# A change to a kernel

A Trainium2 kernel in raw Bass. Each change is traced through the code before it is run; then its result is given, and at the end why.

## The inputs

From the reference program:

~~~python
D_MODEL = 1024
BATCH = 1
SEQ = 256
DEPTH = 1
HEAD_DIM = 64
SCALE = HEAD_DIM ** -0.5
NSA_HEADS = 8
NSA_GROUPS = 2
NSA_HPG = NSA_HEADS // NSA_GROUPS
CMP_LEN = 32
CMP_STRIDE = 16
CMP_HIDDEN = 128
SEL_BLOCK = 64
SEL_TOPN = 8
WINDOW = 256
WIN_QBLOCK = 128
MOBA_HEADS = 4
MOBA_BLOCK = 256
MOBA_TOPK = 3
MEM_LEN = 256
MEM_HEADS = 4
GATHER_QCHUNK = 32
N_BRANCHES = 3
D_FF = -(-8 * D_MODEL // (3 * 256)) * 256
REL_BUCKETS = 32
REL_MAX_DIST = 128
N_BIAS_HEADS = NSA_HEADS + MOBA_HEADS
RMS_EPS = 1e-6
NEG_INF = -1e30
FORCE_SCORE = 1e4
NSA_Q_W = NSA_HEADS * HEAD_DIM
NSA_KV_W = NSA_GROUPS * HEAD_DIM
NSA_GATE_W = NSA_HEADS * 3
MOBA_W = MOBA_HEADS * HEAD_DIM
MEM_W = MEM_HEADS * HEAD_DIM
SPLIT_SIZES = (NSA_Q_W,) + (NSA_KV_W,) * 6 + (NSA_GATE_W,) + (MOBA_W,) * 3 + (MEM_W,) + (D_MODEL,) * N_BRANCHES
IN_WIDTH = sum(SPLIT_SIZES)
kernel_name = 'hybrid_nsa_moba_memory_block'
_drawn_inputs = setup_inputs
def setup_inputs(seed: int = 0) -> dict:
    key = jax.random.key(seed)
    ks = jax.random.split(key, 24)
    def nrm(k, shape, scale):
        return jax.random.normal(k, shape, jnp.float32) * scale
    def gain(k):
        return 1.0 + 0.05 * jax.random.normal(k, (DEPTH, D_MODEL), jnp.float32)
    return {
        'x': nrm(ks[0], (BATCH, SEQ, D_MODEL), 1.0),
        'mem': nrm(ks[1], (BATCH, MEM_LEN, D_MODEL), 1.0),
        'rel_bias': nrm(ks[2], (REL_BUCKETS, N_BIAS_HEADS), 0.1),
        'pre_mix_g': gain(ks[3]),
        'mem_norm_g': gain(ks[4]),
        'post_mix_g': gain(ks[5]),
        'w_in': nrm(ks[6], (DEPTH, D_MODEL, IN_WIDTH), D_MODEL ** -0.5),
        'cmp_pos_k': nrm(ks[7], (DEPTH, CMP_LEN, HEAD_DIM), 0.02),
        'cmp_w1_k': nrm(ks[8], (DEPTH, CMP_LEN * HEAD_DIM, CMP_HIDDEN), (CMP_LEN * HEAD_DIM) ** -0.5),
        'cmp_w2_k': nrm(ks[9], (DEPTH, CMP_HIDDEN, HEAD_DIM), CMP_HIDDEN ** -0.5),
        'cmp_pos_v': nrm(ks[10], (DEPTH, CMP_LEN, HEAD_DIM), 0.02),
        'cmp_w1_v': nrm(ks[11], (DEPTH, CMP_LEN * HEAD_DIM, CMP_HIDDEN), (CMP_LEN * HEAD_DIM) ** -0.5),
        'cmp_w2_v': nrm(ks[12], (DEPTH, CMP_HIDDEN, HEAD_DIM), CMP_HIDDEN ** -0.5),
        'w_mem_kv': nrm(ks[13], (DEPTH, D_MODEL, 2 * MEM_W), D_MODEL ** -0.5),
        'w_nsa_o': nrm(ks[14], (DEPTH, NSA_Q_W, D_MODEL), NSA_Q_W ** -0.5),
        'w_moba_o': nrm(ks[15], (DEPTH, MOBA_W, D_MODEL), MOBA_W ** -0.5),
        'w_mem_o': nrm(ks[16], (DEPTH, MEM_W, D_MODEL), MEM_W ** -0.5),
        'w_mix_out': nrm(ks[17], (DEPTH, D_MODEL, D_MODEL), D_MODEL ** -0.5),
        'pre_ffn_g': gain(ks[18]),
        'post_ffn_g': gain(ks[19]),
        'w_ffn_gate': nrm(ks[20], (DEPTH, D_MODEL, D_FF), D_MODEL ** -0.5),
        'w_ffn_up': nrm(ks[21], (DEPTH, D_MODEL, D_FF), D_MODEL ** -0.5),
        'w_ffn_down': nrm(ks[22], (DEPTH, D_FF, D_MODEL), D_FF ** -0.5),
    }
def setup_inputs(seed=0):
    import zlib
    import numpy as np
    out = dict(_drawn_inputs(seed))
    spreads = {}
    factors = {'mem_norm_g': 2.885, 'cmp_pos_k': 64.0, 'cmp_pos_v': 14.984, 'rel_bias': 3.505}
    for name, (base, spread) in spreads.items():
        noise = np.random.default_rng([zlib.crc32(name.encode()), seed]).standard_normal(out[name].shape)
        drawn = base * np.exp(spread * noise) if base else spread * noise
        out[name] = __import__('jax').numpy.asarray(drawn.astype(out[name].dtype))
    for name, factor in factors.items():
        out[name] = (out[name] * factor).astype(out[name].dtype)
    return out
~~~

## The kernel

This version passes the check below. Parts that the changes do not touch are left out, as marked.

~~~python
from contextlib import ExitStack
import concourse.bass as bass
from concourse import mybir
F32 = mybir.dt.float32
F32R = mybir.dt.float32r
ALU = mybir.AluOpType
ACT = mybir.ActivationFunctionType
AX = mybir.AxisListType.X
P = 128
SEQ = 256
TILES = SEQ // P
D = 1024
KD = D // P
HD = 64
SCALE = HD ** -0.5
NSA_H, GROUPS, HPG = 8, 2, 4
# ... lines 17 to 23 left out
KF = D_FF // P
# ... lines 25 to 29 left out
SLICE = 512
ATT_TAIL = ATT_W - 4 * SLICE
RAW, SUBS = 4, 4
AHEAD = SUBS - 1
B_ATT, B_MEMKV, B_TAIL, B_GATE, B_MOBA, B_MEM, B_GATE_NSA, B_NSA, B_MIX, B_GU, B_DOWN = 0, 4, 5, 6, 10, 12, 14, 16, 18, 20, 31
GU_BLOCKS, GU_W = 11, 256
U_GU, U_DOWN = 32, 54
UNITS = U_DOWN + 2 * KF // 4
V_GATE, V_MOBA, V_MEM, V_GATE_NSA, V_NSA, V_MIX, V_GU, V_DOWN = 24, 40, 42, 44, 52, 56, 2 * U_GU, 2 * U_DOWN
# ... lines 39 to 41 left out
QK_BATCHES = [("compress", 0), ("q", Q_NSA), ("q", Q_NSA + 2), ("k", K_SEL), ("q", Q_MOBA), ("k", K_MOBA), ("k", K_MEM), ("q", Q_MEM)]
QK_COMPRESS, QK_LAST = 0, 7
G_W, MASK_W = 384, 127
G_ROOM = 64
# ... lines 46 to 56 left out
                jobs.append((kind, h, Q_NSA + i, keys, h))
    return jobs
def ends_group(job):
    return job % 4 == 3
# ... lines 61 to 66 stand in the diff
    jobs = job_plan()
    xf = a["x"][0].rearrange("(t p) d -> p t d", p=P)
    memf = a["mem"][0].rearrange("(t p) d -> p t d", p=P)
    gxt, memt = a["gx"], a["memt"].rearrange("(k p) n -> p k n", p=P)
# ... lines 71 to 76 left out
    with ExitStack() as ctx:
        def sb(name, shape, dt=F32, stack=ctx):
            return stack.enter_context(nc.sbuf_tensor(name, shape, dt))
        def psum(name, shape):
            return ctx.enter_context(nc.psum_tensor(name, shape, F32))
        def sem(name):
            return ctx.enter_context(nc.semaphore(name))
# ... lines 84 to 95 stand in the diff
        eps = sb("eps", [P, 1])
        ssq = sb("ssq", [P, 8, TILES])
        part = sb("part", [P, 2, 2, TILES])
        rstd = sb("rstd", [P, 8, TILES])
        small = sb("small", [P, 48])
        with ExitStack() as s:
            memh = sb("memh", [P, KD, SEQ], F32R, s)
            with ExitStack() as early:
                memt0 = sb("memt0", [P, KD, SEQ], F32, early)
            meml = sb("meml", [P, KD, SEQ], F32R, s)
# ... lines 106 to 111 left out
        late = ExitStack()
# ... lines 113 to 147 left out
            jst = sb("jst", [P, 5, JOBS, TILES], F32, s)
        with late:
            ah = sb("ah", [P, KF, SEQ], F32R, late)
# ... lines 151 to 158 stand in the diff
        sbank = psum("sbank", [P, 2, 512])
        ptb = psum("ptb", [P, 512])
        ob = psum("ob", [P, 512])
        quad = [sbank[:, 0], sbank[:, 1], ptb[:], ob[:]]
        loaded = [sem(f"loaded{i}") for i in range(RAW)]
        hi_done = sem("hi_done")
        lo_done = sem("lo_done")
        mm_done = sem("mm_done")
        acc0_done = sem("acc0_done")
        ev = [sem("ev0"), sem("ev1")]
        xd, xsd, memd, memtd = sem("xd"), sem("xsd"), sem("memd"), sem("memtd")
        xtd = [sem(f"xtd{i}") for i in range(5)]
        constd = sem("constd")
        sub0d, sub2d = [sem(f"sub0d{i}") for i in range(2)], sem("sub2d")
        posd, biasd, cmpd, gpostd = sem("posd"), sem("biasd"), sem("cmpd"), sem("gpostd")
        grow_done, g_stored, tb_d = sem("grow_done"), sem("g_stored"), sem("tb_d")
        out_d = sem("out_d")
        zeroed = sem("zeroed")
        dve_c = sem("dve_c")
        ssq_done, root_done, rstd_done = sem("ssq_done"), sem("root_done"), sem("rstd_done")
        tp_done, th_done, tl_done = sem("tp_done"), sem("th_done"), sem("tl_done")
        eps_set, bias_row = sem("eps_set"), sem("bias_row")
        xh_done, xl_done, memh_done, meml_done = sem("xh_done"), sem("xl_done"), sem("memh_done"), sem("meml_done")
        tbc_done = sem("tbc_done")
        qk_pe, qk_ev = sem("qk_pe"), [sem("qk_ev0"), sem("qk_ev1")]
        cmp_pos, cmp_g, cmp_pe, cmp_dve, cmp_act = sem("cmp_pos"), sem("cmp_g"), sem("cmp_pe"), sem("cmp_dve"), sem("cmp_act")
        s_done, x_done, e_done, r_done, p_done = (sem("s_done"), sem("x_done"), sem("e_done"), sem("r_done"),
                                                  sem("p_done"))
        t_done, te_done, pv_done = sem("t_done"), sem("te_done"), sem("pv_done")
        oh_done, ol_done = sem("oh_done"), sem("ol_done")
# ... lines 189 to 197 stand in the diff
            return c - SLICE if c >= SLICE else 3 * SLICE + c
        def prob_cols(kind, t):
            if kind == "mem":
                return 256 * t, 256 * t + 256
            return (0, 128) if t == 0 else (128, 384)
        def turned_pairs(beta):
            kind, first = QK_BATCHES[beta]
            return (qt if kind == "q" else kt)[:, first:first + 2, :]
        def qk_bank(beta):
            bank = ob[:] if beta == QK_LAST else sbank[:, beta % 2]
            return bank.rearrange("p (a n) -> p a n", a=2)
        def compress_bank(kv):
            return (sbank[:, 0], ptb[:])[kv][:, 0:SEQ]
# ... lines 211 to 213 left out
        def half_rows(side):
            return slice(HD * side, HD * side + HD)
        def pair_queries(dst, src):
            return (dst.rearrange("p (i g d) -> p g i d", g=GROUPS, i=HPG),
# ... lines 218 to 242 stand in the diff
                else:
                    load.then_inc(loaded[1], 32)
            plain(2, w_in, 0, SLICE)
            plain(3, w_in, 4, SLICE)
            sp.dma_start(x0[:], xf).then_inc(xd, 16)
            def projection(b):
                w, c, width = (w_memkv, 0, SLICE) if b == B_MEMKV else \
                    (w_in, SLICE * min(b, B_MEMKV), ATT_TAIL if b == B_TAIL else SLICE)
                for half in range(2):
                    plain(2 * b + half, w, 4 * half, c, width)
            projection(2)
            sp.wait_ge(grow_done, 2)
            sp.dma_start(g_scratch, grow[:]).then_inc(g_stored, 16)
            sp.dma_start(memt0[:], memt).then_inc(memtd, 16)
            projection(3)
            sp.dma_start(mems[:], memf).then_inc(memd, 16)
            projection(B_MEMKV)
            sp.wait_ge(g_stored, 16)
            sp.dma_start(tb[:], bass.AP(g_scratch.tensor, 0, [[1, P], [G_W, BIAS_H], [1, SEQ]])).then_inc(tb_d, 16)
            projection(B_TAIL)
            u = 2 * B_GATE
            for gate_blocks, weights in (((2, 3, 4, 5), (w_moba, w_mem)), ((0, 1), ())):
# ... lines 265 to 268 left out
                for w in weights:
                    unit(u, u % RAW, [(raw[:, u % RAW, 2 * n:2 * n + 2, :], w[:, :, SLICE * n:SLICE * n + SLICE])
# ... lines 271 to 275 left out
            for n in range(2):
                for half in range(2):
                    plain(u, w_mix, 4 * half, SLICE * n)
                    u += 1
            def gate_up(i, j):
                for half in range(2):
                    u, slot = U_GU + 2 * i + half, (2 * j + half) % RAW
# ... lines 283 to 292 stand in the diff
                for c in (0, 2):
                    n, k = divmod(4 * j + c, KF)
                    cut.append((raw[:, u % RAW, c:c + 2, :], w_down[:, k:k + 2, SLICE * n:SLICE * n + SLICE]))
                unit(u, u % RAW, cut)
            for t in range(TILES):
                for n in range(2):
                    c = slice(SLICE * n, SLICE * n + SLICE)
                    sp.wait_ge(fin_done[n], t + 1)
                    sp.dma_start(outf[:, t, c], xs[:, t, c]).then_inc(out_d, 16)
            sp.wait_ge(out_d, 16 * 4)
        @block.gpsimd
        def _(pool):
# ... lines 305 to 313 left out
            pool.wait_ge(mm_done, 4)
# ... lines 315 to 323 left out
            for t, seen in ((0, 7), (1, NCMP)):
                src = tb[:, 0:NSA_H, 96 + P * t:97 + P * t]
# ... lines 326 to 330 left out
            for n, (kind, *_r) in enumerate(jobs):
                pool.wait_ge(r_done, n + 1)
                for t in range(TILES):
                    lo, hi = prob_cols(kind, t)
                    ins = nc.gpsimd.tensor_scalar(sx[:, n % 2, lo:hi], sx[:, n % 2, lo:hi], jst[:, 4, n, t:t + 1], 1.0,
                                                  ALU.mult, ALU.mult)
# ... lines 337 to 339 left out
            nc.gpsimd.dma_start(gpost[:], bass.AP(a["post_mix_g"].tensor, 0, [[0, P], [1, D]])).then_inc(gpostd, 16)
            for t in range(TILES):
                pool.wait_ge(ev[t], B_MIX + 2)
# ... lines 343 to 359 stand in the diff
                elif k in (4, 5):
                    act.wait_ge(sub2d, 16)
                else:
                    act.wait_ge(loaded[k // 4], 32)
                nc.scalar.activation(wh[:, k // 2, k % 2], raw[:, k // 4, k % 4], ACT.Copy).then_inc(hi_done, 1)
# ... lines 365 to 372 stand in the diff
                    act.wait_ge(acc0_done, b + 1)
                else:
                    act.wait_ge(mm_done, v_last + 1)
            def round_hi(r, j):
                act.wait_ge(tp_done, 4 * (r - 2) + j + 1)
                bank = quad[j]
                if r == 3:
                    t, k0 = j // 2, 4 * (j % 2)
                    for kk in range(4):
                        g = 2 * KD + k0 + kk
                        ins = nc.scalar.activation(xh[:, k0 + kk, P * t:P * t + P], bank[:, P * kk:P * kk + P], ACT.Copy,
                                                   scale=gcol[:, g:g + 1])
# ... lines 385 to 390 left out
            def x_hi(k):
                act.wait_ge(xtd[k if k < 2 else 1 + k // 2], 16)
                nc.scalar.activation(xh[:, k], xt0[:, k], ACT.Copy, scale=gcol[:, KD + k:KD + k + 1]).then_inc(xh_done, 1)
            def mem_hi(k):
                nc.scalar.activation(memh[:, k], memt0[:, k], ACT.Copy, scale=gcol[:, k:k + 1]).then_inc(memh_done, 1)
            def roots(i, t0=0, t1=TILES):
                nc.scalar.activation(small[:, 2 * i + t0:2 * i + t1], ssq[:, i, t0:t1], ACT.Sqrt, bias=eps[:],
                                     scale=1.0 / D).then_inc(root_done, 1)
# ... lines 399 to 402 left out
            def squares_of(i, src, t):
                nc.scalar.activation(src[:, t], src[:, t], ACT.Square, accum_out=ssq[:, i, t:t + 1]).then_inc(ssq_done, 1)
# ... lines 405 to 410 left out
            def evac_cols(b):
                v_last = 4 * b + 3
                hi_to(v_last + AHEAD)
                act.wait_ge(rstd_done, 2 if b >= B_MEMKV else 1)
                wait_block(b, 0, v_last)
                if b == B_MEMKV:
                    dst, i, w = kvm[:, 0, :], 0, SLICE
                else:
                    w, c = width(v_last), pat_col(SLICE * min(b, B_MEMKV))
                    dst, i = pat[:, 0, c:c + w], 1
                src = acc[:, b % 2, 0, 0:w]
                if b == B_ATT:
                    dst, src = pair_queries(dst, src)
# ... lines 424 to 428 left out
            def compress_input(kv):
                bank = compress_bank(kv)
                for g in range(GROUPS):
                    for jj in range(2):
                        src = bank[HD * g:HD * g + HD, jj:jj + 1]
# ... lines 434 to 466 left out
            nc.scalar.activation(gsig[:], pat[:, :, pat_col(C_GN):pat_col(C_GN) + 3 * NSA_H], ACT.Tanh,
                    scale=0.5).then_inc(cmp_act, 1)
# ... lines 469 to 476 left out
            def evac_gate(b, v_last):
                for t in range(TILES):
# ... lines 479 to 481 left out
                    nc.scalar.activation(gates[:, t, c:c + SLICE], acc[:, b % 2, t], ACT.Tanh,
                                         scale=rstd[:, 4, t:t + 1]).then_inc(ev[t], 1)
            def evac_pt(n):
# ... lines 485 to 487 left out
                nc.scalar.activation(turned[n % 6], ptb[:].rearrange("p (t q) -> p t q", t=2), ACT.Copy).then_inc(te_done, 1)
            def evac_o(n):
                if ends_group(n):
                    p, count = group_output(n)
                    act.wait_ge(pv_done, n // 4 + 1)
                    nc.scalar.activation(oh[:, p:p + count, :], ob[:, 0:256 * count].rearrange("p (a n) -> p a n", a=count),
                                         ACT.Copy).then_inc(oh_done, 1)
            for n in range(JOBS + 2):
                hi_to(V_GATE + n + AHEAD)
                if n == CMP_SLOT:
                    act.wait_ge(t_done, CMP_SLOT)
                    nc.scalar.activation(pct[:], ptb[:], ACT.Copy).then_inc(te_done, 1)
                if n < JOBS:
                    kind = jobs[n][0]
                    act.wait_ge(x_done, n + 1)
                    src = sbank if kind == "mem" else sx
                    if n >= 2:
                        act.wait_ge(t_done, t_count(n - 2))
                    for t in range(TILES):
                        lo, hic = prob_cols(kind, t)
# ... lines 508 to 521 left out
            hi_to(V_NSA - 1 + AHEAD)
            evac_gate(B_GATE_NSA + 1, V_NSA - 1)
            hi_to(V_NSA + 2 + AHEAD)
            for j in range(2):
                round_hi(2, j)
            hi_to(V_MIX + AHEAD)
            for j in range(2, 4):
                round_hi(2, j)
            nc.scalar.preload_act_table(ACT.Sqrt)
            def squares(i, n, t, b, v_last):
# ... lines 532 to 538 stand in the diff
                squares(0, 0, t, B_MIX, V_MIX + 3)
            hi_to(V_MIX + 7)
            squares(0, 1, 0, B_MIX + 1, V_MIX + 7)
            act.wait_ge(sum_done, 1)
            roots(2, 0, 1)
            hi_to(V_GU + 1)
            round_hi(3, 0)
            hi_to(V_GU + 2)
# ... lines 547 to 550 left out
            hi_to(V_GU + 3)
            for j in (2, 3):
                round_hi(3, j)
            hi_to(V_GU + AHEAD + 3)
            for n in range(2):
                act.wait_ge(x1_done[n], 2)
            for t in range(TILES):
                nc.scalar.activation(yb[:, t], xs[:, t], ACT.Square, accum_out=ssq[:, 3, t:t + 1]).then_inc(ssq_done, 1)
            act.wait_ge(ssq_done, 6)
# ... lines 560 to 594 stand in the diff
                hi_to(v_last + AHEAD)
                for t in range(TILES):
                    squares(1, n, t, B_DOWN + n, v_last)
                    if n:
                        act.wait_ge(sum_done, 3 + t)
                        roots(4, t, t + 1)
# ... lines 601 to 611 stand in the diff
                                        ALU.subtract).then_inc(lo_done, 1)
# ... lines 613 to 619 stand in the diff
                chain[0] += 1
                ins.then_inc(dve_c, 1)
                dve.wait_ge(dve_c, chain[0])
            def wait_block(b, t, v_last):
                if t == 0:
                    dve.wait_ge(acc0_done, b + 1)
                else:
                    dve.wait_ge(mm_done, v_last + 1)
            def round_lo(r, j):
                dve.wait_ge(th_done, 4 * (r - 2) + j + 1)
                bank = quad[j]
                if r == 3:
                    t, k0 = j // 2, 4 * (j % 2)
                    for kk in range(4):
# ... lines 634 to 644 left out
            def x_lo(k):
                dve.wait_ge(xh_done, k + 1)
                nc.vector.scalar_tensor_tensor(xl[:, k], xt0[:, k], gcol[:, KD + k:KD + k + 1], xh[:, k].bitcast(F32),
                                               ALU.mult, ALU.subtract).then_inc(xl_done, 1)
            def mem_lo(k):
                dve.wait_ge(memh_done, k + 1)
                nc.vector.scalar_tensor_tensor(meml[:, k], memt0[:, k], gcol[:, k:k + 1], memh[:, k].bitcast(F32),
                                               ALU.mult, ALU.subtract).then_inc(meml_done, 1)
            nc.vector.memset(eps[:], EPS).then_inc(eps_set, 1)
            def reciprocals(i, slot):
                nc.vector.reciprocal(rstd[:, slot, :], small[:, 2 * i:2 * i + 2]).then_inc(rstd_done, 1)
# ... lines 656 to 660 left out
            nc.vector.tensor_scalar(grow[:, MASK_W:MASK_W + SEQ], ob[0:BIAS_H, 0:SEQ], 1.0 / SCALE, None,
                                    ALU.mult).then_inc(grow_done, 1)
            nc.vector.memset(grow[:, 0:MASK_W], MASKED / SCALE)
            nc.vector.memset(grow[:, MASK_W + SEQ:G_W], 0.0).then_inc(grow_done, 1)
# ... lines 665 to 674 left out
            def evac_cols(b):
# ... lines 676 to 678 left out
                if b == B_MEMKV:
                    dst, i, w = kvm[:, 1, :], 0, SLICE
                else:
                    w, c = width(v_last), pat_col(SLICE * min(b, B_MEMKV))
                    dst, i = pat[:, 1, c:c + w], 1
                src = acc[:, b % 2, 1, 0:w]
                if b == B_ATT:
                    dst, src = pair_queries(dst, src)
                nc.vector.tensor_scalar(dst, src, rstd[:, i, 1:2], None, ALU.mult).then_inc(ev[1], 1)
            def compress_input_v():
                bank = compress_bank(1)
                dve.wait_ge(qk_pe, QK_COMPRESS + 1)
                for g in range(GROUPS):
                    for jj in range(2):
                        src = bank[HD * g:HD * g + HD, jj:jj + 1]
# ... lines 694 to 783 left out
            for n in range(JOBS + 2):
                if n < JOBS:
# ... lines 786 to 789 left out
                    else:
                        if n >= 2:
                            dve.wait_ge(t_done, t_count(n - 2))
                        for t in range(TILES):
                            c0, c1 = prob_cols(kind, t)
                            nc.vector.tensor_tensor(sx[:, n % 2, c0:c1], sbank[:, n % 2, c0:c1], tb[:, bh, c1 - c0 - 1::-1],
                                    ALU.add).then_inc(dve_c, 1)
# ... lines 797 to 804 left out
                    nc.vector.tensor_scalar(jst[:, 1, n, :], jst[:, 0, n, :], -SCALE, None, ALU.mult).then_inc(x_done, 1)
# ... lines 806 to 810 left out
                if n < JOBS:
                    dve.wait_ge(e_done, n + 1)
                    if kind in ("sel", "win"):
                        link(nc.vector.reciprocal(jst[:, 3, n, :], jst[:, 2, n, :]))
                        nc.vector.tensor_tensor(jst[:, 4, n, :], jst[:, 3, n, :], gview[:, :, h, 1 if kind == "sel" else 2],
                                ALU.mult).then_inc(r_done, 1)
                    else:
                        nc.vector.reciprocal(jst[:, 4, n, :], jst[:, 2, n, :]).then_inc(r_done, 1)
                if n == CMP_SLOT - 2:
# ... lines 820 to 824 left out
                    for t in range(TILES):
                        f8 = cst[:, 3, NSA_H * t:NSA_H * t + NSA_H]
                        ins = nc.vector.scalar_tensor_tensor(
                            pcz[:, t].rearrange("p g i c -> p (g i) c")[:, :, 0:NCMP], xc[:, t, :, 0:NCMP], row_any[:, t:t + 1],
                            bass.AP(f8.tensor, f8.offset, [f8.ap[0], [1, NSA_H], [0, NCMP]]), ALU.mult, ALU.mult)
                    ins.then_inc(cmp_dve, 1)
                if n >= 2 and ends_group(n - 2):
                    p, count = group_output(n - 2)
                    dve.wait_ge(oh_done, (n - 2) // 4 + 1)
                    nc.vector.tensor_tensor(ol[:, p:p + count, :], ob[:, 0:256 * count].rearrange("p (a n) -> p a n", a=count),
                                            oh[:, p:p + count, :].bitcast(F32), ALU.subtract).then_inc(ol_done, 1)
            merge(B_NSA)
            lo_to(V_NSA + 2 + AHEAD)
            for j in range(2):
                round_lo(2, j)
            merge(B_NSA + 1)
            lo_to(V_MIX + AHEAD)
            for j in range(2, 4):
# ... lines 843 to 850 stand in the diff
                                        ALU.add).then_inc(sum_done, 1)
            def norm(t, root_count, slot, c):
                dve.wait_ge(root_done, root_count)
                nc.vector.reciprocal(rstd[:, slot, t:t + 1], small[:, c + t:c + t + 1]).then_inc(rstd_done, 1)
                dve.wait_ge(rstd_done, root_count)
            def add_residual(i, t, n, slot, signal):
                cols = slice(SLICE * n, SLICE * n + SLICE)
                dve.wait_ge(ev[t], B_MIX + 1 + 2 * i + n)
                nc.vector.scalar_tensor_tensor(xs[:, t, cols], yb[:, t, cols], rstd[:, slot, t:t + 1], xs[:, t, cols],
                                               ALU.mult, ALU.add).then_inc(signal[n], 1)
            dve.wait_ge(gpostd, 16)
            dve.wait_ge(xsd, 16)
            lo_to(V_MIX + 3 + AHEAD)
# ... lines 864 to 873 left out
            lo_to(V_GU + 2)
# ... lines 875 to 879 left out
            lo_to(V_GU + 3)
            add_residual(0, 1, 1, 2, x1_done)
            for j in (2, 3):
                round_lo(3, j)
            lo_to(V_GU + AHEAD + 3)
            dve.wait_ge(root_done, 5)
# ... lines 886 to 916 stand in the diff
                gain(1, 0, t, B_DOWN)
            lo_to(V_DOWN + 21)
            for t in range(TILES):
# ... lines 920 to 924 left out
        @block.tensor
        def _(pe):
            def product(bank, h, l, k, t, slot, s, w, first, last):
                c = slice(P * t, P * t + P)
                nc.tensor.matmul(bank[:, 0:w], h[:, k, c], wh[:, slot, s, 0:w], start=first, stop=False)
                nc.tensor.matmul(bank[:, 0:w], h[:, k, c], wl[:, slot, s, 0:w], start=False, stop=False)
                return nc.tensor.matmul(bank[:, 0:w], l[:, k, c], wh[:, slot, s, 0:w], start=False, stop=last)
            def sub(v, slot, parity, h, l, k0, w, first, last):
                pe.wait_ge(lo_done, v + 1 + SUBS)
                for t in range(TILES):
                    for s in range(2):
                        ins = product(acc[:, parity, t], h, l, k0 + s, t, slot, s, w,
                                      first and s == 0, last and s == 1)
                    if t == 0 and last:
                        ins.then_inc(acc0_done, 1)
                ins.then_inc(mm_done, 1)
            def free_acc(b):
                if b < 2:
                    return
                for t in range(TILES):
                    pe.wait_ge(ev[t], b - 1)
# ... lines 946 to 953 left out
            def first_block(after):
                for k in range(PIECES):
                    slot, s = k // 2, k % 2
                    pe.wait_ge(hi_done, k + 1)
# ... lines 958 to 960 left out
                    pe.wait_ge(lo_done, k + 1)
# ... lines 962 to 988 left out
            def transpose_bank(r, j, src):
                bank = quad[j]
                if r == 3:
                    t, k0 = j // 2, 4 * (j % 2)
# ... lines 993 to 1006 left out
            def qk_batch(beta, blocks_ready, sources):
# ... lines 1008 to 1017 left out
                for i, src in enumerate(sources):
                    dst = compress_bank(i) if beta == QK_COMPRESS else qk_bank(beta)[:, i]
# ... lines 1020 to 1174 left out
            for n in range(2):
                v, b = V_NSA + 2 * n, B_NSA + n
                free_acc(b)
                sub(v, v % SUBS, b % 2, oh, ol, 4, SLICE, True, False)
# ... lines 1179 to 1182 left out
                sub(v + 1, (v + 1) % SUBS, b % 2, oh, ol, 6, SLICE, False, True)
            whole_block(B_MIX, V_MIX, 4, xh, xl, ready=lambda i: pe.wait_ge(tl_done, i + 1),
                        after={0: [lambda: merged_banks(2, 4)]})
            free_acc(B_MIX + 1)
# ... lines 1187 to 1224 stand in the diff
    dist = np.arange(SEQ)
    exact = BUCKETS // 2
    safe = np.maximum(dist, 1).astype(np.float32)
# ... lines 1228 to 1260 left out
~~~

## The check

Each version is built for the chip and then run in the instruction-level simulator with its race detector on. The run must end, and the outputs must be finite and agree with the reference within bounds. A version can fail by a data race, a semaphore race, a deadlock, NaN or inf, wrong values, a read of memory that it has not written, or a refusal by the build. The simulator fills memory that was never written with NaN and refuses most reads of bytes that still belong to an earlier tile. The race detector takes semaphore waits and drains, with what follows from them, as order. Queue order serves between TensorE's matmuls and transposes, except in the row-tile case below; on another engine it does not order a compute instruction's write after an earlier compute instruction's read, whatever the distance. It also counts as data races, when nothing orders them, two engines on one PSUM bank and 32-partition quadrant, reads included; two matmuls from different row tiles of one tiling mode into one bank and quadrant; and two Pool instructions in which different Q7 cores both read or both write the same 16 partitions, the cores being counted from each operand's start partition. A wait on an engine's compute instruction covers its earlier compute instructions. Most reads of SBUF or PSUM bytes last written under another tensor's name are refused, padding included.

## Change 1, to the kernel above

~~~diff
--- before.py
+++ after.py
@@ -61,6 +61,15 @@
 CMP_SLOT = 4
 def t_count(job):
     return job + 1 if job < CMP_SLOT - 1 else job + 2
+def unit_of(v):
+    w = v - V_GU
+    if 4 <= w < 4 * GU_BLOCKS:
+        return U_GU + w // 4 * 2 + w % 2, w % 4 // 2
+    return v // 2, v % 2
+def is_features(v):
+    return 4 <= v - V_GU < 4 * GU_BLOCKS
+def holds_features(u):
+    return not isinstance(u, int) or U_GU + 2 <= u < U_DOWN
 def look_ahead(n):
     return AHEAD - 1 if n < 6 else AHEAD
 def build_layer(nc, a, out, g_scratch):
@@ -84,12 +93,12 @@
         raw = sb("raw", [P, RAW, 4, SLICE])
         wh = sb("wh", [P, SUBS, 2, SLICE], F32R)
         wl = sb("wl", [P, SUBS, 2, SLICE], F32R)
-        xh = sb("xh", [P, KD, SEQ], F32R)
         with ExitStack() as early:
-            gx = sb("gx", [P, G_ROOM + KD * SEQ], F32, early)
+            gx = sb("gx", [P, G_ROOM + KD * 2 * SEQ], F32, early)
         sb("gains", [P, G_ROOM])
-        xl = sb("xl", [P, KD, SEQ], F32R)
-        gcol, xt0 = gx[:, 0:3 * KD], gx[:, G_ROOM:].rearrange("p (k n) -> p k n", k=KD)
+        xlh = sb("xlh", [P, KD, 2, SEQ], F32R)
+        xl, xh = xlh[:, :, 0, :], xlh[:, :, 1, :]
+        gcol, xt0 = gx[:, 0:3 * KD], gx[:, G_ROOM:].rearrange("p (k h n) -> p k h n", k=KD, h=2)[:, :, 0, :]
         const0 = sb("const0", [P, P + TILES + GROUPS * NCMP])
         add_groups = const0[:, P + TILES:]
         ident, row_any = const0[:, 0:P], const0[:, P:P + TILES]
@@ -151,8 +160,9 @@
             al = sb("al", [P, KF, SEQ], F32R, late)
             yb = sb("yb", [P, TILES, D], F32, late)
             tmp = sb("tmp", [P, TILES, SLICE], F32, late)
-            silu = sb("silu", [P, TILES, GU_W], F32, late)
-            act_tok = sb("act_tok", [P, TILES, GU_W], F32, late)
+            glu = sb("glu", [P, TILES, 2, GU_W], F32, late)
+            silu, act_tok = glu[:, :, 0, :], glu[:, :, 1, :]
+            rowr = sb("rowr", [P, SEQ], F32, late)
             xs = sb("xs", [P, TILES, D], F32, late)
             gpost = sb("gpost", [P, D], F32, late)
         acc = psum("acc", [P, 2, TILES, 512])
@@ -189,9 +199,19 @@
         silu_done, prod_done, at_done, ah_done, al_done = (sem("silu_done"), sem("prod_done"), sem("at_done"),
                                                            sem("ah_done"), sem("al_done"))
         y_done, m_done = sem("y_done"), sem("m_done")
+        rowr_pe, rowr_done, gate_done = sem("rowr_pe"), sem("rowr_done"), sem("gate_done")
+        copy_done, halves_done = sem("copy_done"), sem("halves_done")
         x1_done, fin_done = [sem("x1_done0"), sem("x1_done1")], [sem("fin_done0"), sem("fin_done1")]
         sq_done, sum_done, scaled = sem("sq_done"), sem("sum_done"), sem("scaled")
         block = ctx.enter_context(nc.Block())
+        def x_columns(k0, k1):
+            return gxt[:, G_ROOM + SEQ * k0:G_ROOM + SEQ * k1].rearrange("p (k n) -> p k n", n=SEQ)
+        def raw_part(slot, part, features):
+            if features:
+                return raw[:, slot].rearrange("p k (g c n) -> p k g c n", g=2, c=2)[:, :, :, part, :]
+            return raw[:, slot, 2 * part:2 * part + 2, :]
+        def part_of(tile, slot):
+            return tile[:, slot].rearrange("p a (b g n) -> p (a b) g n", b=2, g=2)
         def width(v):
             return ATT_TAIL if v // 4 == B_TAIL else SLICE
         def pat_col(c):
@@ -218,25 +238,24 @@
                     src.rearrange("p (g i d) -> p g i d", g=GROUPS, i=HPG))
         @block.sync
         def _(sp):
-            def free_slot(u):
+            def free_slot(u, half):
                 if isinstance(u, int) and u < RAW:
                     return
                 d = u - RAW
-                sp.wait_ge(lo_done, 4 * d + 4 if isinstance(d, int) and d < 2 else 2 * d + 6)
+                freed_at = 4 * d + 4 if isinstance(d, int) and d < 2 else 2 * d + (7 if holds_features(d) and half == 0 else 6)
+                sp.wait_ge(lo_done, freed_at)
             def unit(u, slot, parts):
-                free_slot(u)
+                free_slot(u, slot % 2)
                 for dst, src in parts:
                     sp.dma_start(dst, src).then_inc(loaded[slot], 32 // len(parts))
             def plain(u, src, k0, c0, w=SLICE):
                 unit(u, u % RAW, [(raw[:, u % RAW, :, 0:w], src[:, k0:k0 + 4, c0:c0 + w])])
-            def x_columns(k0, k1):
-                return slice(G_ROOM + SEQ * k0, G_ROOM + SEQ * k1)
             for s in range(2):
                 sp.dma_start(raw[:, 0, s], w_in[:, s, 0:SLICE]).then_inc(sub0d[s], 16)
             sp.dma_start(raw[:, 0, 2:4], w_in[:, 2:4, 0:SLICE]).then_inc(loaded[0], 32)
             for half in range(2):
                 k = 4 + 2 * half
-                sp.dma_start(gx[:, x_columns(k, k + 2)], gxt[:, x_columns(k, k + 2)]).then_inc(xtd[3 + half], 16)
+                sp.dma_start(xt0[:, k:k + 2], x_columns(k, k + 2)).then_inc(xtd[3 + half], 16)
                 load = sp.dma_start(raw[:, 1, 2 * half:2 * half + 2], w_in[:, k:k + 2, 0:SLICE])
                 if half == 0:
                     load.then_inc(sub2d, 16)
@@ -283,10 +302,11 @@
                     unit(u, slot, [(raw[:, slot, :, GU_W * c:GU_W * c + GU_W],
                                     w[:, 4 * half:4 * half + 4, bass.ds(i * GU_W, GU_W)])
                                    for c, w in enumerate((w_gate, w_up))])
-            gate_up(0, 0)
-            with nc.sync.Fori(0, (GU_BLOCKS - 1) // 2) as it:
+            for i in range(3):
+                gate_up(i, i % 2)
+            with nc.sync.Fori(0, (GU_BLOCKS - 3) // 2) as it:
                 for j in range(2):
-                    gate_up(it * 2 + (1 + j), 1 - j)
+                    gate_up(it * 2 + (3 + j), 1 - j)
             for j in range(2 * KF // 4):
                 u = U_DOWN + j
                 cut = []
@@ -343,17 +363,18 @@
             nc.gpsimd.dma_start(gpost[:], bass.AP(a["post_ffn_g"].tensor, 0, [[0, P], [1, D]])).then_inc(gpostd, 16)
         @block.scalar
         def _(act):
-            for i, (k0, k1) in enumerate(((0, 1), (1, 2), (2, 4))):
-                cols = slice(G_ROOM + SEQ * k0 if k0 else 0, G_ROOM + SEQ * k1)
-                nc.scalar.dma_start(gx[:, cols], gxt[:, cols]).then_inc(xtd[i], 16)
+            nc.scalar.dma_start(gx[:, 0:G_ROOM + SEQ], gxt[:, 0:G_ROOM + SEQ]).then_inc(xtd[0], 16)
+            for i, (k0, k1) in ((1, (1, 2)), (2, (2, 4))):
+                nc.scalar.dma_start(xt0[:, k0:k1], x_columns(k0, k1)).then_inc(xtd[i], 16)
             nc.scalar.preload_act_table(ACT.Sqrt)
             split = [0]
-            def hi(v, slot, half, w, first_load):
+            def hi(v, k, slot, part, w, first_load, features):
                 act.wait_ge(loaded[slot], first_load)
                 if not (isinstance(v, int) and v < SUBS):
                     act.wait_ge(mm_done, v - SUBS + 1)
-                k = (2 * slot + half) % SUBS
-                nc.scalar.activation(wh[:, k, :, 0:w], raw[:, slot, 2 * half:2 * half + 2, 0:w], ACT.Copy).then_inc(hi_done, 1)
+                src = raw_part(slot, part, features)
+                dst = part_of(wh, k) if features else wh[:, k, :, 0:w]
+                nc.scalar.activation(dst, src if features else src[:, :, 0:w], ACT.Copy).then_inc(hi_done, 1)
             def first_hi(k):
                 if k < 2:
                     act.wait_ge(sub0d[k], 16)
@@ -365,8 +386,8 @@
             def hi_to(v_end):
                 while split[0] <= min(v_end, 2 * UNITS - 1):
                     v = split[0]
-                    u = v // 2
-                    hi(v, u % RAW, v % 2, width(v), 32 * (u // RAW + 1))
+                    u = unit_of(v)[0]
+                    hi(v, v % SUBS, u % RAW, unit_of(v)[1], width(v), 32 * (u // RAW + 1), is_features(v))
                     split[0] += 1
             def wait_block(b, t, v_last):
                 if t == 0:
@@ -532,7 +553,7 @@
                 wait_block(b, t, v_last)
                 if n:
                     act.wait_ge(sq_done, 4 * i + 2)
-                nc.scalar.activation(tmp[:, t], acc[:, b % 2, t], ACT.Square,
+                nc.scalar.activation(tmp[:, t], acc[:, b % 2, t], ACT.Square, scale=rstd[:, 3, t:t + 1] if i else 1.0,
                         accum_out=part[:, i, n, t:t + 1]).then_inc(sq_done, 1)
             hi_to(V_MIX + 3 + AHEAD)
             for t in range(TILES):
@@ -560,35 +581,66 @@
             roots(3)
             nc.scalar.preload_act_table(ACT.Silu)
             def ffn_hi(i, j, s):
+                block, w = divmod(AHEAD + s, 4)
+                parity = (j + block) % 2
                 v = V_GU + AHEAD + s + 4 * i
-                vj = AHEAD + s + 4 * j
-                hi(v, (vj // 2) % RAW, vj % 2, SLICE, ((V_GU + vj) // 2 // RAW + 1) * 32 + (i - j) * 16)
-            def ffn_ah(i):
-                act.wait_ge(at_done, i + 1)
-                nc.scalar.activation(ah[:, bass.ds(i * 2, 2), :], ptb[:], ACT.Copy).then_inc(ah_done, 1)
-            def ffn_act(i, j, first):
-                for s in range(4):
-                    if not first:
-                        ffn_hi(i, j, s)
-                    if s == 2 and not first:
-                        ffn_ah(i - 1)
+                hi(v, w % SUBS, 2 * parity + w % 2, w // 2, SLICE, (U_GU // RAW + 1) * 32 + (i + (block - parity)) * 16, True)
+            def silu_tokens():
                 for t in range(TILES):
                     if t == 0:
-                        act.wait_ge(acc0_done, i + (B_GU + 1))
+                        act.wait_ge(acc0_done, B_GU + 1)
                     else:
-                        act.wait_ge(mm_done, i * 4 + (V_GU + 4))
-                    if not first:
-                        act.wait_ge(prod_done, i * 2 + (t - 1))
-                    nc.scalar.activation(silu[:, t], acc[:, j % 2, t, 0:GU_W], ACT.Silu,
-                            scale=rstd[:, 3, t:t + 1]).then_inc(silu_done, 1)
+                        act.wait_ge(mm_done, V_GU + 4)
+                    nc.scalar.activation(silu[:, t], acc[:, B_GU % 2, t, 0:GU_W], ACT.Silu,
+                                         scale=rstd[:, 3, t:t + 1]).then_inc(silu_done, 1)
+            def ah_turned():
+                act.wait_ge(at_done, 1)
+                nc.scalar.activation(ah[:, 0:2, :], ptb[:], ACT.Copy).then_inc(ah_done, 1)
+            def second_halves(i, c):
+                act.wait_ge(mm_done, i * 4 + (V_GU + 2 * c + 2))
+                if not isinstance(i, int) or i > 1:
+                    act.wait_ge(al_done, 2 * i + (c - 2))
+                nc.scalar.activation(glu[:, c], acc[:, 1 - c, :, SEQ:2 * SEQ], ACT.Copy).then_inc(copy_done, 1)
+            def silu_features(i, c):
+                act.wait_ge(gate_done, 2 * i + (c - 1))
+                nc.scalar.activation(silu[:, c], silu[:, c], ACT.Silu).then_inc(silu_done, 1)
+            def ah_features(i, c):
+                act.wait_ge(prod_done, 2 * i + (c + 1))
+                nc.scalar.activation(ah[:, bass.ds(i * 2 + c, 1), :], act_tok[:, c:c + 1], ACT.Copy).then_inc(ah_done, 1)
+            def ffn_act(i, j, parts=None):
+                for s in range(4):
+                    block, c = (i - 1, 1) if s < 2 else (i, 0)
+                    if s % 2 == 0:
+                        second_halves(block, c)
+                    if parts is None:
+                        ffn_hi(i, j, s)
+                    elif s < len(parts):
+                        hi_to(parts[s])
+                    (silu_features, ah_features)[s % 2](block, c)
             act.wait_ge(rstd_done, 5)
-            ffn_act(0, 0, True)
-            with nc.scalar.Fori(0, (GU_BLOCKS - 1) // 2) as it:
+            silu_tokens()
+            hi_to(V_GU + 4 + AHEAD + 1)
+            act.wait_ge(rowr_pe, 1)
+            nc.scalar.activation(rowr[:], sbank[:, 0, 0:SEQ], ACT.Copy).then_inc(rowr_done, 1)
+            ah_turned()
+            second_halves(1, 0)
+            hi_to(V_GU + 4 + AHEAD + 2)
+            silu_features(1, 0)
+            hi_to(V_GU + 4 + AHEAD + 3)
+            ah_features(1, 0)
+            ffn_act(2, 0)
+            with nc.scalar.Fori(0, (GU_BLOCKS - 5) // 2) as it:
                 for j in range(2):
-                    ffn_act(it * 2 + (1 + j), 1 - j, False)
-            split[0] = V_GU + 4 * GU_BLOCKS + AHEAD
+                    ffn_act(it * 2 + (3 + j), 1 - j)
+            split[0] = V_GU + 4 * (GU_BLOCKS - 2) + AHEAD
+            for i in (GU_BLOCKS - 2, GU_BLOCKS - 1):
+                ffn_act(i, i % 2, [split[0] + s for s in range(4)])
+            second_halves(GU_BLOCKS - 1, 1)
+            hi_to(V_DOWN + AHEAD)
+            silu_features(GU_BLOCKS - 1, 1)
+            hi_to(V_DOWN + 1 + AHEAD)
+            ah_features(GU_BLOCKS - 1, 1)
             hi_to(V_DOWN + 2 + AHEAD)
-            ffn_ah(GU_BLOCKS - 1)
             nc.scalar.preload_act_table(ACT.Sqrt)
             for n in range(2):
                 v_last = V_DOWN + 11 * n + 10
@@ -601,11 +653,14 @@
         @block.vector
         def _(dve):
             split = [0]
-            def lo(v, slot, half, w):
+            def lo(v, k, slot, part, w, features):
                 dve.wait_ge(hi_done, v + 1 + SUBS)
-                k = (2 * slot + half) % SUBS
-                nc.vector.tensor_tensor(wl[:, k, :, 0:w], raw[:, slot, 2 * half:2 * half + 2, 0:w],
-                                        wh[:, k, :, 0:w].bitcast(F32), ALU.subtract).then_inc(lo_done, 1)
+                src = raw_part(slot, part, features)
+                if features:
+                    nc.vector.tensor_tensor(part_of(wl, k), src, part_of(wh, k).bitcast(F32), ALU.subtract).then_inc(lo_done, 1)
+                else:
+                    nc.vector.tensor_tensor(wl[:, k, :, 0:w], src[:, :, 0:w], wh[:, k, :, 0:w].bitcast(F32),
+                                            ALU.subtract).then_inc(lo_done, 1)
             def first_lo(k):
                 dve.wait_ge(hi_done, k + 1)
                 nc.vector.tensor_tensor(wl[:, k // 2, k % 2], raw[:, k // 4, k % 4], wh[:, k // 2, k % 2].bitcast(F32),
@@ -613,7 +668,7 @@
             def lo_to(v_end):
                 while split[0] <= min(v_end, 2 * UNITS - 1):
                     v = split[0]
-                    lo(v, v // 2 % RAW, v % 2, width(v))
+                    lo(v, v % SUBS, unit_of(v)[0] % RAW, unit_of(v)[1], width(v), is_features(v))
                     split[0] += 1
             chain = [0]
             def link(ins):
@@ -843,8 +898,11 @@
                 round_lo(2, j)
             def gain(i, n, t, b0):
                 dve.wait_ge(sq_done, 4 * i + 2 * n + t + 1)
-                nc.vector.tensor_tensor(yb[:, t, SLICE * n:SLICE * n + SLICE], acc[:, (b0 + n) % 2, t],
-                                        gpost[:, SLICE * n:SLICE * n + SLICE], ALU.mult).then_inc(ev[t], 1)
+                y, bank, g = yb[:, t, SLICE * n:SLICE * n + SLICE], acc[:, (b0 + n) % 2, t], gpost[:, SLICE * n:SLICE * n + SLICE]
+                if i:
+                    nc.vector.scalar_tensor_tensor(y, bank, rstd[:, 3, t:t + 1], g, ALU.mult, ALU.mult).then_inc(ev[t], 1)
+                else:
+                    nc.vector.tensor_tensor(y, bank, g, ALU.mult).then_inc(ev[t], 1)
             def sum_halves(i, t):
                 dve.wait_ge(sq_done, 4 * i + 2 + t + 1)
                 nc.vector.tensor_tensor(ssq[:, 2 * i + 2, t:t + 1], part[:, i, 0, t:t + 1], part[:, i, 1, t:t + 1],
@@ -886,31 +944,60 @@
             reciprocals(3, 3)
             dve.wait_ge(rstd_done, 5)
             def ffn_lo(i, j, s):
-                vj = AHEAD + s + 4 * j
-                lo(V_GU + AHEAD + s + 4 * i, (vj // 2) % RAW, vj % 2, SLICE)
-            def ffn_al(i):
-                dve.wait_ge(ah_done, i + 1)
-                nc.vector.tensor_tensor(al[:, bass.ds(i * 2, 2), :], ptb[:].rearrange("p (k n) -> p k n", k=2),
-                                        ah[:, bass.ds(i * 2, 2), :].bitcast(F32), ALU.subtract).then_inc(al_done, 1)
-            def ffn_dve(i, j, first):
+                block, w = divmod(AHEAD + s, 4)
+                lo(V_GU + AHEAD + s + 4 * i, w % SUBS, 2 * ((j + block) % 2) + w % 2, w // 2, SLICE, True)
+            def products_tokens():
+                for t in range(TILES):
+                    dve.wait_ge(silu_done, t + 1)
+                    nc.vector.tensor_tensor(act_tok[:, t], acc[:, B_GU % 2, t, GU_W:2 * GU_W], silu[:, t],
+                                            ALU.mult).then_inc(prod_done, 1)
+            def al_turned():
+                dve.wait_ge(ah_done, 1)
+                nc.vector.tensor_tensor(al[:, 0:2, :], ptb[:].rearrange("p (k n) -> p k n", k=2),
+                                        ah[:, 0:2, :].bitcast(F32), ALU.subtract).then_inc(al_done, 1)
+            def sums_features(i, c):
+                dve.wait_ge(copy_done, 2 * i + (c - 1))
+                nc.vector.tensor_tensor(glu[:, c], acc[:, 1 - c, :, 0:SEQ], glu[:, c], ALU.add).then_inc(halves_done, 1)
+                dve.wait_ge(halves_done, 2 * i + (c - 1))
+                nc.vector.tensor_tensor(silu[:, c], silu[:, c], rowr[:], ALU.mult).then_inc(gate_done, 1)
+            def products_features(i, c):
+                dve.wait_ge(silu_done, 2 * i + (c + 1))
+                nc.vector.tensor_tensor(act_tok[:, c], act_tok[:, c], silu[:, c], ALU.mult).then_inc(prod_done, 1)
+            def al_features(i, c):
+                dve.wait_ge(ah_done, 2 * i + c)
+                nc.vector.tensor_tensor(al[:, bass.ds(i * 2 + c, 1), :], act_tok[:, c:c + 1], ah[:, bass.ds(i * 2 + c, 1), :].bitcast(F32),
+                                        ALU.subtract).then_inc(al_done, 1)
+            def ffn_dve(i, j, parts=None):
                 for s in range(4):
-                    if not first:
+                    block, c = (i - 1, 1) if s < 2 else (i, 0)
+                    if s % 2 == 0:
+                        sums_features(block, c)
+                    if parts is None:
                         ffn_lo(i, j, s)
-                    if s == 2 and not first:
-                        ffn_al(i - 1)
-                for t in range(TILES):
-                    dve.wait_ge(silu_done, i * 2 + (t + 1))
-                    if not first:
-                        dve.wait_ge(at_done, i)
-                    nc.vector.scalar_tensor_tensor(act_tok[:, t], acc[:, j % 2, t, GU_W:2 * GU_W], rstd[:, 3, t:t + 1],
-                                                   silu[:, t], ALU.mult, ALU.mult).then_inc(prod_done, 1)
-            ffn_dve(0, 0, True)
-            with nc.vector.Fori(0, (GU_BLOCKS - 1) // 2) as it:
+                    elif s < len(parts):
+                        lo_to(parts[s])
+                    (products_features, al_features)[s % 2](block, c)
+            products_tokens()
+            lo_to(V_GU + 4 + AHEAD + 1)
+            al_turned()
+            dve.wait_ge(rowr_done, 1)
+            sums_features(1, 0)
+            lo_to(V_GU + 4 + AHEAD + 2)
+            products_features(1, 0)
+            lo_to(V_GU + 4 + AHEAD + 3)
+            al_features(1, 0)
+            ffn_dve(2, 0)
+            with nc.vector.Fori(0, (GU_BLOCKS - 5) // 2) as it:
                 for j in range(2):
-                    ffn_dve(it * 2 + (1 + j), 1 - j, False)
-            split[0] = V_GU + 4 * GU_BLOCKS + AHEAD
-            lo_to(V_DOWN + 2 + AHEAD)
-            ffn_al(GU_BLOCKS - 1)
+                    ffn_dve(it * 2 + (3 + j), 1 - j)
+            split[0] = V_GU + 4 * (GU_BLOCKS - 2) + AHEAD
+            for i in (GU_BLOCKS - 2, GU_BLOCKS - 1):
+                ffn_dve(i, i % 2, [split[0] + s for s in range(4)])
+            sums_features(GU_BLOCKS - 1, 1)
+            lo_to(V_DOWN + AHEAD)
+            products_features(GU_BLOCKS - 1, 1)
+            lo_to(V_DOWN + 1 + AHEAD)
+            al_features(GU_BLOCKS - 1, 1)
             dve.wait_ge(gpostd, 32)
             lo_to(V_DOWN + 10 + AHEAD)
             for t in range(TILES):
@@ -1187,38 +1274,56 @@
             by_tiles(B_MIX + 1, V_MIX + 4, 4, xh, xl, 0, after={(1, 2): [lambda: new_x_bank(0, 0), lambda: new_x_bank(0, 1)]})
             free_acc(B_GU)
             by_tiles(B_GU, V_GU, 4, xh, xl, 0, ready=4, after={(0, 2): [lambda: new_x_bank(1, 0)], (0, 3): [lambda: new_x_bank(1, 1)]})
+            def features_sub(v, slot, c, half):
+                pe.wait_ge(lo_done, v + 1 + SUBS)
+                h, l = part_of(wh, slot), part_of(wl, slot)
+                for gu in range(2):
+                    for kk in range(4):
+                        k = 4 * half + kk
+                        nc.tensor.matmul(acc[:, 1 - c, gu], h[:, kk, gu], xlh[:, k].rearrange("p h n -> p (h n)"),
+                                         start=(k == 0), stop=False)
+                        ins = nc.tensor.matmul(acc[:, 1 - c, gu, SEQ:2 * SEQ], l[:, kk, gu], xh[:, k], start=False, stop=(k == KD - 1))
+                    if gu == 0 and (c, half) == (1, 1):
+                        ins.then_inc(acc0_done, 1)
+                ins.then_inc(mm_done, 1)
             def ffn_body(i, j, first):
-                if first:
-                    free_acc(B_GU + 1)
-                else:
-                    pe.wait_ge(prod_done, i * 2 - 2)
                 for s in range(4):
-                    sub(i * 4 + (V_GU + s), s, j, xh, xl, 2 * s, SLICE, s == 0, s == 3)
-                    if s == 1:
-                        ffn_turn_at(i)
-            def ffn_turn_at(i):
-                pe.wait_ge(prod_done, i * 2)
-                if not isinstance(i, int) or i > 1:
-                    pe.wait_ge(al_done, i - 1)
-                for kk in range(2):
-                    for t in range(TILES):
-                        ins = nc.tensor.transpose(ptb[:, 256 * kk + P * t:256 * kk + P * t + P],
-                                                  act_tok[:, t, P * kk:P * kk + P], ident)
-                ins.then_inc(at_done, 1)
+                    if first and s == 0:
+                        free_acc(B_GU + 1)
+                    elif first and s == 2:
+                        pe.wait_ge(prod_done, 2)
+                    elif s % 2 == 0:
+                        pe.wait_ge(halves_done, 2 * i + (s // 2 - 3))
+                    slot = s
+                    features_sub(i * 4 + (V_GU + s), slot, s // 2, s % 2)
+                    if first and s == 0:
+                        pe.wait_ge(rstd_done, 5)
+                        for t in range(TILES):
+                            r = rstd[:, 3, t:t + 1]
+                            ins = nc.tensor.transpose(sbank[:, 0, P * t:P * t + P],
+                                                      bass.AP(r.tensor, r.offset, [r.ap[0], [0, P]]), ident)
+                        ins.then_inc(rowr_pe, 1)
+                    if first and s == 1:
+                        pe.wait_ge(prod_done, 2)
+                        for kk in range(2):
+                            for t in range(TILES):
+                                ins = nc.tensor.transpose(ptb[:, 256 * kk + P * t:256 * kk + P * t + P],
+                                                          act_tok[:, t, P * kk:P * kk + P], ident)
+                        ins.then_inc(at_done, 1)
             ffn_body(1, 1, True)
             ffn_body(2, 0, False)
             with nc.tensor.Fori(0, (GU_BLOCKS - 3) // 2) as it:
                 for j in range(2):
                     ffn_body(it * 2 + (3 + j), 1 - j, False)
             for n in range(2):
-                pe.wait_ge(prod_done, 2 * (GU_BLOCKS - 1 + n))
+                pe.wait_ge(halves_done, 2 * (GU_BLOCKS - 1) - 1 + n)
+                if n == 0:
+                    pe.wait_ge(al_done, 2 * (GU_BLOCKS - 1) - 1)
                 for i in range(11 if n == 0 else 8):
                     v = V_DOWN + 11 * n + i
+                    if n == 0 and i == 10:
+                        pe.wait_ge(al_done, 2 * (GU_BLOCKS - 1) + 1)
                     sub(v, v % SUBS, (B_DOWN + n) % 2, ah, al, 2 * i, SLICE, i == 0, i == 10)
-                    if n == 0 and i == 1:
-                        ffn_turn_at(GU_BLOCKS)
-                    if n == 0 and i == 8:
-                        pe.wait_ge(al_done, GU_BLOCKS)
             by_tiles(B_DOWN + 1, V_DOWN + 19, 3, ah, al, 16, first=False)
 def bucket_onehot():
     import numpy as np
~~~

### Trace

1. Hunks in order.
- `unit_of`, `is_features`, `holds_features`: new unit/part map for subs 68..107.
- `gx` doubles; `xlh` interleaves `xl` and `xh`; `xt0` becomes strided.
- `glu` holds `silu` and `act_tok`; `rowr` is added; `xs` and `gpost` shift 1024 bytes.
- New semaphores and the views `raw_part`, `part_of`.
- SP: `free_slot` threshold, strided x loads, loop split 3 + 8.
- ACT: x loads, `hi`, `hi_to`, `squares` scale, feature-major FFN.
- DVE: `lo`, `gain`, FFN sums and products.
- PE: `features_sub`, `rowr` transposes, down-projection waits.

2. Early x aliasing. Does `xh` now sit on bytes that a load still writes? `gx` has 64 + 4096 columns; `gains` plus `xlh` is the same 64 + 4096. Loads write `gx[:, 0:G_ROOM + SEQ]`, which is `gcol` and k=0, h=0, then `xt0[:, k0:k1]`, h=0 only. `xh` is h=1, never loaded. `xl[:, k]` overlays `xt0[:, k]`, and `x_lo` waits `xh_done`, so ACT's read of it is finished. Source and destination are both [P, k, 256]. Later reads of `xl` and `xh` carry the name `xlh`, the writer's name. `xtd` indices 0, 1, 2 are kept. No overlap.

3. Raw reuse. Block i has units 32+2i and 33+2i. Subs run (half 0, c0), (half 1, c0), (half 0, c1), (half 1, c1). For unit 34 the last use is v=70, and lo_done after v is v+5 = 75; `free_slot` gives 2*34+7 = 75. For unit 35 the last use is v=71, count 76 = 2*35+6. Unit 36 replaces token-major unit 32: 70, last v=65. Unit 54 replaces unit 50: 107, v=102. SP's loop covers i=3..10 (four trips), with slot parity i%2. Every threshold is the last reader's.

4. Load threshold in `ffn_hi`. At i=2, j=0, s=0: v=75, block 0, w=3, parity 0, slot 1, part 1, threshold 288+32 = 320. Unit 37: 32*(37//4+1) = 320. At s=1: v=76, parity 1, slot 2, threshold 288+(2+0)*16 = 320; unit 38 also gives 320. At i=8, s=1: block 9, unit 50, 32*13 = 416, and 288+(8+0)*16 = 416. These agree.

5. Views. `raw_part` gives [P,4,2,128] with part as the inner 128 columns. `part_of` merges a (step 512) and b (step 256) into four k of step 256, then g, n: the same shape. Stationary `h[:, kk, gu]` is 128 columns. Moving `xlh[:, k]` flattened is 512 columns, one bank of output. The operands are legal: F32R on both sides, written as F32R.

6. Accumulation. For each gu, k=0 starts `acc[:, 1 - c, gu]`, a bank of its own, and sets all 512 columns. Then l·xh adds to columns 256:512. Left holds hi·xl; right holds hi·xh + lo·xh. Could the missing stop on the left columns matter? The Trainium skill's PSUM page says last_mm has no observable effect, and the final matmul in that bank does stop. The sum gives the same three products as before.

7. Bank reuse. `ffn_body(1)` s=0 writes `acc[:,1]` after `free_acc(21)`; s=2 writes `acc[:,0]` after prod_done 2, after both token reads. For i=2, s=0 waits halves_done 1, and `sums_features(1,0)` makes 2i+c-1 = 1. s=2 waits 2, from (1,1). In the middle, i=5 waits 7 and 8, from (4,0) and (4,1). ACT's copy precedes the DVE sum through `copy_done`, so halves_done covers both engines. For down, n=0 is block 31, parity 1, waits 19 = (10,0); n=1, parity 0, waits 20 = (10,1). Ordered.

8. SBUF chain for (i,c). Copy makes 2i+c-1; gate makes 2i+c-1; silu makes 2i+c+1 (two token signals first); prod makes 2i+c+1; ah and al make 2i+c. The waits printed are the same numbers. DVE reads its own sum after `halves_done`. It reads its product in `al_features` after ah_done, which itself followed prod_done. Rewriting `glu[:, c]` waits al_done 2i+c-2, exactly (i-1,c). At i=1 that wait is absent: is the token `act_tok` still being transposed? `ah_turned` waits at_done, and PE had waited prod_done 2, so both earlier readers are finished. This closes for c=0 and c=1.

9. `rowr`. PE waits rstd_done 5 and transposes a column repeated 128 times, so every output partition holds token scales along the free axis. `sbank[:, 0]` was quad[0]; block 0 with `ready=4` needs the new x tiles, although the body of `by_tiles` is left out. ACT waits `rowr_pe`, DVE waits `rowr_done`. Written before read.

10. Deadlock, opening. ACT hi 71, 72 need mm_done 68, 69; PE sub 68 needs only loaded splits and the free bank. `rowr_pe` follows sub 68; the turn follows sub 69 and prod_done 2, issued first on DVE. `second_halves(1,0)` needs 70, sub 69. hi 74 needs 71, sub 70, gated by prod_done 2. `ffn_act(2,0)` resumes at 75. In steady state s=3, v=70+4i needs sub 66+4i, gated by halves (i-1,1), which DVE gave at s=0. It advances.

11. Deadlock, end. Three trips cover i=3..8; split is then 64+36+3 = 103. Block 9 splits 103..106, block 10 splits 107..110, then 111. hi 112 needs sub 108, the first down sub, which needs halves 19 and al_done 19 = (9,1), both given in block 10's body. Down i=0..9 read k up to 19. i=10 reads k=20, 21 after al_done 21 = (10,1), whose DVE place follows only lo 112. No cycle. `acc0_done` still rises once per block.

12. Values. Gate is scaled by `rowr` before Silu; up is left unscaled, in the token block too. The down output is scaled by `rstd[:, 3]` both in `squares` and in `gain`. The factor is per token, so this is equal algebra. Feature i*256+c*128+p goes to `ah` row i*2+c, the order `w_down` expects.

13. Remaining places. `xs` and `gpost` move 1024 bytes over earlier tenants, and the waits before their loads are left out; nothing printed shows a fault. Space growth is 1 KiB. Copy needs no table change, since the skill's ScalarE page puts it in every set.

14. Forecast. No printed line yields a fault. The riskiest new access is ACT rewriting `glu[:, c]` while DVE may still read `act_tok`, closed by `act.wait_ge(al_done, 2 * i + (c - 2))`. Residual doubt lies in the shifted late tensors and the left-out uses of `xh` and `xt0`. A pass is expected.

Verdict before the run: it passes the check (chance of passing: 85 in 100).

### Result

The version passed the check. It also gave the right result on a Trainium2 chip.

## Why change 1 passed

A near version failed with a data race:

~~~text
RaceCondition: Single-core race (core 0)
WRITE(raw) without proper synchronization with prior op READ(raw) which is Activation instruction #342, but this WRITE is only synchronized with Activation instructions through #340. The current op is SDMA packets on HWDGE queue of SP (qSPDynamicHW) engines 0,1,2,3,4,5,6,7,8,9,10,11,12,13,14,15 (#96 on engine 0).
Prior Instruction I-1114 : ACT Activation wait:S[mm_done]>=R[Activation_tmp_1111] out=[dt.float32r@wh_set+2048:[[4096, 128], [1, 1024]]] in=[dt.float32@raw_set+4224:[[8192, 128], [256, 8], [1, 128]], 0, 1, 0] func=ActivationFunctionType.Copy  update:S[hi_done]++1
[cut]
~~~

From that version to this one (the hunks that bear on the fault; one other is left out):

~~~diff
--- before.py
+++ after.py
@@ -608,10 +608,13 @@
                 act.wait_ge(prod_done, 2 * i + (c + 1))
                 nc.scalar.activation(ah[:, bass.ds(i * 2 + c, 1), :], act_tok[:, c:c + 1], ACT.Copy).then_inc(ah_done, 1)
-            def ffn_act(i, j):
+            def ffn_act(i, j, parts=None):
                 for s in range(4):
                     block, c = (i - 1, 1) if s < 2 else (i, 0)
                     if s % 2 == 0:
                         second_halves(block, c)
-                    ffn_hi(i, j, s)
+                    if parts is None:
+                        ffn_hi(i, j, s)
+                    elif s < len(parts):
+                        hi_to(parts[s])
                     (silu_features, ah_features)[s % 2](block, c)
             act.wait_ge(rstd_done, 5)
@@ -627,8 +630,10 @@
             ah_features(1, 0)
             ffn_act(2, 0)
-            with nc.scalar.Fori(0, (GU_BLOCKS - 3) // 2) as it:
+            with nc.scalar.Fori(0, (GU_BLOCKS - 5) // 2) as it:
                 for j in range(2):
                     ffn_act(it * 2 + (3 + j), 1 - j)
-            split[0] = V_GU + 4 * GU_BLOCKS + AHEAD
+            split[0] = V_GU + 4 * (GU_BLOCKS - 2) + AHEAD
+            for i in (GU_BLOCKS - 2, GU_BLOCKS - 1):
+                ffn_act(i, i % 2, [split[0] + s for s in range(4)])
             second_halves(GU_BLOCKS - 1, 1)
             hi_to(V_DOWN + AHEAD)
@@ -963,10 +968,13 @@
                 nc.vector.tensor_tensor(al[:, bass.ds(i * 2 + c, 1), :], act_tok[:, c:c + 1], ah[:, bass.ds(i * 2 + c, 1), :].bitcast(F32),
                                         ALU.subtract).then_inc(al_done, 1)
-            def ffn_dve(i, j):
+            def ffn_dve(i, j, parts=None):
                 for s in range(4):
                     block, c = (i - 1, 1) if s < 2 else (i, 0)
                     if s % 2 == 0:
                         sums_features(block, c)
-                    ffn_lo(i, j, s)
+                    if parts is None:
+                        ffn_lo(i, j, s)
+                    elif s < len(parts):
+                        lo_to(parts[s])
                     (products_features, al_features)[s % 2](block, c)
             products_tokens()
@@ -980,8 +988,10 @@
             al_features(1, 0)
             ffn_dve(2, 0)
-            with nc.vector.Fori(0, (GU_BLOCKS - 3) // 2) as it:
+            with nc.vector.Fori(0, (GU_BLOCKS - 5) // 2) as it:
                 for j in range(2):
                     ffn_dve(it * 2 + (3 + j), 1 - j)
-            split[0] = V_GU + 4 * GU_BLOCKS + AHEAD
+            split[0] = V_GU + 4 * (GU_BLOCKS - 2) + AHEAD
+            for i in (GU_BLOCKS - 2, GU_BLOCKS - 1):
+                ffn_dve(i, i % 2, [split[0] + s for s in range(4)])
             sums_features(GU_BLOCKS - 1, 1)
             lo_to(V_DOWN + AHEAD)
~~~

The place most easily broken is the look-ahead out of the last feature block. At i=10, `ffn_hi` and `ffn_lo` would compute v=107..110, but 108..110 are down-projection subs, whose weights lie as plain halves of one unit. Here blocks 9 and 10 leave the loop and use `hi_to(parts[s])` and `lo_to(parts[s])`, so `unit_of` gives 108 and 109 unit 54 and 110 unit 55, with `is_features` false.

The near version looped through block 10. For v=110 its `ffn_hi` arithmetic gives slot 2, part 1. The message prints `raw_set+4224`, that is 2*2048 + 128 elements, and `wh_set+2048`, slot 2 = 110 % 4, with a register wait as in a loop. The overwriting load is likely unit 58, into slot 2. `free_slot` asks for 2*54+6 = 114, the lo of v=109. ACT issues hi 109, `silu_features`, hi 110, which matches sync through #340 and a racing #342.

The deciding rule comes from code and message: a load into a slot must be ordered after its last reader, and for a down-projection unit such as 54 `2 * d + 6` names that reader only if the subs read it by the plain map. The near version's misplaced reads would also feed wrong weights to 108..110 (not run).

The trace in hindsight. The forecast was right. Steps 3 and 11 came nearest to deciding it: unit 54 replaces unit 50 at 107, and split 103 gives 103..106, 107..110, then 111. Step 11 counted these but never asked which raw layout 108..110 read, the point the near version broke. Step 9 rested on the left-out body of `by_tiles`, and step 13 on left-out waits before the loads of `xs` and `gpost`; the pass settles both for the checker and the correct chip run shows no harm there.

To carry over. When a look-ahead loop crosses from one weight layout to another, work out the last trip's look-ahead indices and check that slot, part and slot-free threshold all use the layout of the sub being prepared, not of the loop's own block.
